# A change to a kernel

A Trainium2 kernel in raw Bass. Each change is traced through the code before it is run; then its result is given, and at the end why.

## The inputs

From the reference program:

~~~python
D_MODEL = 1024
BATCH = 1
SEQ = 512
DEPTH = 1
D_SSM = 512
SSM_GROUP = 16
N_SSM_GROUPS = D_SSM // SSM_GROUP
SSM_STATE = 64
D_ATTN = 512
HEAD_DIM = 64
N_HEADS = D_ATTN // HEAD_DIM
D_MIX = D_SSM + D_ATTN
D_IN = D_SSM + 3 * D_ATTN
MOBA_BLOCK = 256
MOBA_TOPK = 3
Q_CHUNK = 32
N_BUCKETS = 32
MAX_DISTANCE = 128
N_MEM = 256
X_HEADS = 4
X_HEAD_DIM = 128
D_X = X_HEADS * X_HEAD_DIM
D_FF = 2816
CONV_W = 3
EPS = 1e-6
NEG = -1e30
kernel_name = 'hybrid_s5_moba_memxattn_convffn'
~~~

The reference program's inputs, by name, type and shape:

~~~text
x: float32 [1, 512, 1024]
mem: float32 [1, 256, 1024]
norm_mix: float32 [1, 1024]
w_in: float32 [1, 1024, 2048]
attn_qn: float32 [1, 64]
attn_kn: float32 [1, 64]
ssm_lam_re: float32 [1, 32, 64]
ssm_lam_im: float32 [1, 32, 64]
ssm_log_step: float32 [1, 32]
ssm_b_re: float32 [1, 32, 64, 16]
ssm_b_im: float32 [1, 32, 64, 16]
ssm_c_re: float32 [1, 32, 16, 64]
ssm_c_im: float32 [1, 32, 16, 64]
ssm_d: float32 [1, 512]
ssm_w_glu: float32 [1, 512, 512]
ssm_b_glu: float32 [1, 512]
gnorm_ssm: float32 [1, 512]
gnorm_attn: float32 [1, 512]
w_out: float32 [1, 1024, 1024]
rel_bias: float32 [32, 8]
norm_xattn: float32 [1, 1024]
norm_mem: float32 [1, 1024]
x_wq: float32 [1, 1024, 512]
x_wkv: float32 [1, 1024, 1024]
x_wo: float32 [1, 512, 1024]
x_qn: float32 [1, 128]
x_kn: float32 [1, 128]
norm_ffn: float32 [1, 1024]
ffn_w_up: float32 [1, 1024, 5632]
ffn_conv_w: float32 [1, 3, 1, 5632]
ffn_conv_b: float32 [1, 5632]
ffn_w_down: float32 [1, 2816, 1024]
~~~

## The kernel

This version passes the check below. Parts that the changes do not touch are left out, as marked.

~~~python
import math
from contextlib import ExitStack
import numpy as np
import concourse.bass as bass
from concourse import mybir
T = 512
TT = T // 128
D = 1024
KD = D // 128
DS = 512
G, CG, NS = 32, 16, 64
GP = G // 2
H, HD = 8, 64
M = 256
MT = M // 128
# ... lines 16 to 20 left out
NB, MAXD = 32, 128
L = 8
NC = T // L
QG = 8
NQ = G // QG
QP = QG // 2
# ... lines 27 to 30 left out
COL = {}
_at = 0
for _n, _k in GAINS:
    COL[_n] = _at
    _at += _k
NG = _at
U_SSM, U_Q, U_K, U_V, U_MK, U_GLU = 0, 4, 8, 12, 16, 20
# ... lines 38 to 54 left out
    half = NB // 2
# ... lines 56 to 66 left out
def layer(nc, A, out):
    f32, f32r = mybir.dt.float32, mybir.dt.float32r
    ALU, ACT, AX = mybir.AluOpType, mybir.ActivationFunctionType, mybir.AxisListType
    scr_u = nc.dram_tensor("scr_u", (DS, L, NC), f32).ap()
# ... lines 71 to 74 left out
    with ctx:
        def sb(name, shape, dt=f32):
            return ctx.enter_context(nc.sbuf_tensor(name, shape, dt))
        def sem(name):
            return ctx.enter_context(nc.semaphore(name))
        wring = sb("wring", [128, 4, 2, 1024], f32r)
        xs = sb("xs", [128, 2, KD, T], f32r)
        bs = sb("bs", [128, 2, 2048], f32r)
# ... lines 83 to 86 left out
        relb = sb("relb", [NB + 1, H])
        gcol = sb("gcol", [128, NG])
# ... lines 89 to 92 left out
        pw = sb("pw", [128, 2, GP, L + 1])
# ... lines 94 to 99 left out
        quart = sb("quart", [128, 1])
        F = sb("F", [128, 4096 + 12416 + 2048 + 2048 + 2048 + 4096])
        def region(at, *dims):
            n = int(np.prod(dims))
            v = F[:, at:at + n]
            if len(dims) == 1:
                return v
            names = "abcd"[:len(dims)]
            return v.rearrange(f"p ({' '.join(names)}) -> p {' '.join(names)}",
# ... lines 109 to 119 stand in the diff
        zb = region(R0 + 7424, 2, QP, NC)
        dtmp = region(R0 + 7936, 4, QP, NC)
        ptmp = region(R0 + 8960, 2, 576)
# ... lines 123 to 130 left out
        mkrow = region(R0 + 4096, MT, 512)
        kxT = region(R0 + 5120, XH, M)
        xv = region(R0 + 6144, MT, 512)
# ... lines 134 to 136 left out
        uT = region(R1, NQ, T)
# ... lines 138 to 141 left out
        qk = region(R1 + 2048, TT, 512)
# ... lines 143 to 146 left out
        vrow = region(R1 + 4096, TT, 512)
# ... lines 148 to 153 left out
        head_sq = {"q": qz_odd, "k": kT}
        xr = region(R2, TT, D)
        cv = region(R2, 4, T)
        memr = mrow.rearrange("p (t d) -> p t d", t=MT)
# ... lines 158 to 162 left out
        mem_in, conv_in = sem("mem_in"), sem("conv_in")
# ... lines 164 to 170 stand in the diff
        h_in, gffn_in = sem("h_in"), sem("gffn_in")
# ... lines 172 to 181 left out
        act_hi, act_lo = sem("act_hi"), sem("act_lo")
# ... lines 183 to 185 left out
        xn_ready = sem("xn_ready")
        xr_ready, x2r_ready = sem("xr_ready"), sem("x2r_ready")
        nrow_in, lre_ready = sem("nrow_in"), sem("lre_ready")
        stp_ready, sa_ready, mag_ready = sem("stp_ready"), sem("sa_ready"), sem("mag_ready")
# ... lines 190 to 196 stand in the diff
        logit_ready, pv_done = sem("logit_ready"), sem("pv_done")
# ... lines 198 to 201 left out
        def use(bank, name):
            uses[name] = (bank, fills[bank])
            fills[bank] += 1
        def plan():
            use(4, "nmix"); use(5, "lam")
            for b in range(4):
# ... lines 208 to 232 stand in the diff
                use(7, f"pv{t}")
            use(0, "mk0"); use(1, "mk1")
# ... lines 235 to 263 left out
        DONE = {m: f"u{m}" for m in range(4)}
# ... lines 265 to 274 left out
        def fill(pe, name, r=0):
            bank, n = uses[name]
            if n > 0:
                pe.wait_ge(bank_free[bank], r + n)
            return pb[bank]
        def filled(ins, name):
            ins.then_inc(bank_full[uses[name][0]], 1)
        def read(eng, name, r=0):
            bank, n = uses[name]
            eng.wait_ge(bank_full[bank], r + (n + 1))
            return pb[bank]
        def drained(ins, name):
            ins.then_inc(bank_free[uses[name][0]], 1)
        def after_drain(eng, name, r=0):
            bank, n = uses[name]
            eng.wait_ge(bank_free[bank], r + (n + 1))
# ... lines 291 to 360 left out
        def load_chunk(eng, c, r=0):
            if c >= 2:
                eng.wait_ge(hi_done, r * 4 + 2 * (c - 1))
                eng.wait_ge(lo_done, r * 4 + 2 * (c - 1))
            src = chunk_src(c, r)
            eng.dma_start(raw[:, c % 2, :].rearrange("p (k n) -> p k n", k=src.shape[1]), src)\
               .then_inc(raw_in[c % 2], 16)
# ... lines 368 to 373 left out
        def split_hi(act, u, r=0):
# ... lines 375 to 388 left out
        def split_lo(dve, u, r=0):
            dve.wait_ge(hi_done, r * 4 + (u + 1))
            g = unit_gain(u)
            if g is None:
                ins = nc.vector.tensor_tensor(w_unit(u, 1), raw_unit(u), w_unit(u, 0).bitcast(f32), ALU.subtract)
            else:
                for k in range(2):
                    ins = nc.vector.scalar_tensor_tensor(
                        out=w_unit(u, 1)[:, k, :], in0=raw_unit(u)[:, k, :], scalar=gcol[:, g + k:g + k + 1],
                        in1=w_unit(u, 0)[:, k, :].bitcast(f32), op0=ALU.mult, op1=ALU.subtract)
            ins.then_inc(lo_done, 1)
# ... lines 400 to 408 left out
        EV = [("x", TT, D), ("mem", MT, D), ("q", TT * H, HD), ("k", TT * H, HD), ("mk", MT * XH, XD),
              ("ss", TT, DS), ("ya", TT, DS), ("x2", TT, D)]
        EV += [(f"qx{t}", XH, XD) for t in range(TT)] + [(f"x3{t}", 1, D) for t in range(TT)]
        EVN = {n: i for i, (n, _, _) in enumerate(EV)}
        EVC, at = {}, 0
# ... lines 414 to 418 left out
        rs = sb("rs", [128, at])
# ... lines 420 to 426 left out
        hbglu = sb("hbglu", [128, 4])
# ... lines 428 to 438 left out
        def _(sync):
# ... lines 440 to 456 left out
            for name, k in GAINS:
# ... lines 458 to 464 left out
                else:
                    sync.dma_start(grow[r:r + k, :], src.rearrange("(a n) -> a n", n=128)).then_inc(gain_in, 16)
                    n_gain += 1
            assert n_gain == N_GAIN
            for t in range(MT):
                sync.dma_start(memr[:, t, :], A["mem"][0, t * 128:(t + 1) * 128, :]).then_inc(mem_in, 16)
# ... lines 471 to 474 left out
            sync.dma_start(crow[44:88, 1, :], A["ffn_conv_b"][0].rearrange("(a n) -> a n", n=128)).then_inc(conv_in, 16)
# ... lines 476 to 488 stand in the diff
                if q == 0:
                    sync.wait_ge(zero_ok, 1)
                else:
                    read(sync, f"yo{q - 1}")
                for d in range(L):
                    sync.dma_start(toep[d * CG:(d + 1) * CG, :, (L - 1 - d) * CG:],
                                   kt[0:CG, :, 0:(d + 1) * CG]).then_inc(t_in[q], 16)
            def y_back(q):
                after_drain(sync, f"yo{q}")
                sync.dma_start(scr_y[q].rearrange("p g k -> p (g k)"), yb).then_inc(sy_out[q], 16)
                sync.wait_ge(sy_out[q], 16)
                if q >= 1:
                    sync.wait_ge(zz_ready, q)
                v = scr_y[q].rearrange("(j c) g k -> g c j k", c=CG)
# ... lines 503 to 529 stand in the diff
                sync.dma_start(hres[:, t, :], A["x"][0, t * 128:(t + 1) * 128, :]).then_inc(h_in, 16)
            for c in range(12, U_UP // 2):
                load_chunk(sync, c)
                if c == U_XQ // 2 + 1:
                    sync.wait_ge(logit_ready, TT * H)
                    sync.dma_start(gffn, A["norm_ffn"].to_broadcast([128, D])).then_inc(gffn_in, 16)
# ... lines 536 to 549 left out
        def _(pool):
            n_step = [0]
            def link(ins):
                n_step[0] += 1
                ins.then_inc(pool_step, 1)
                pool.wait_ge(pool_step, n_step[0])
            def mul(o, a, b):
                return nc.gpsimd.tensor_tensor(o, a, b, ALU.mult)
            def cmul(o_re, o_im, a_re, a_im, b_re, b_im, t1, t2, sign=ALU.add):
                mul(t1, a_re, b_re)
                link(mul(t2, a_im, b_im))
                link(nc.gpsimd.tensor_tensor(o_re, t1, t2, ALU.subtract))
                mul(t1, a_re, b_im)
                link(mul(t2, a_im, b_re))
                return nc.gpsimd.tensor_tensor(o_im, t1, t2, sign)
            nc.gpsimd.memset(gq[:, :], 0.0).then_inc(gq_zero, 1)
            link(nc.gpsimd.memset(ident[:, :], 0.0))
            nc.gpsimd.affine_select(out=ident[:, :], in_=ident[:, :], compare_op=ALU.not_equal,
                                    fill=1.0, base=0, pattern=[[-1, 128]], channel_multiplier=1)\
# ... lines 569 to 572 left out
            def view(t, *dims):
                n = int(np.prod(dims))
# ... lines 575 to 589 stand in the diff
                return nc.gpsimd.tensor_scalar(o, a, s1, s2, o1, o2)
            c = lambda i: sp[:, i, :]
            ab_re, ab_im, a_im = pw[:, 0, :, 1], pw[:, 1, :, 1], lam[:, GP:2 * GP]
            pool.wait_ge(lre_ready, 1)
            pool.wait_ge(stp_ready, 1)
            mul(c(3), c(11), c(2)).then_inc(sa_ready, 1)
# ... lines 596 to 605 left out
            pool.wait_ge(sin_ready, 1)
# ... lines 607 to 613 stand in the diff
            mul(c(17), ab_im, c(11))
            link(mul(c(18), c(14), a_im))
# ... lines 616 to 621 left out
            t1, t2 = view(ptmp[:, 0, :], GP, CG), view(ptmp[:, 1, :], GP, CG)
# ... lines 623 to 626 left out
            def pow_event(i):
                name, w, _ = EV[i]
# ... lines 629 to 636 stand in the diff
                t1, t2 = view(ptmp[:, 0, :], QP, L, CG), view(ptmp[:, 1, :], QP, L, CG)
                p = [pw[:, i, g0:g0 + QP, 0:L].unsqueeze(3).to_broadcast(shape) for i in range(2)]
                b = [bb[:, i, g0:g0 + QP, :].unsqueeze(2).to_broadcast(shape) for i in range(2)]
                o = [view(w1p[q][:, i, :], QP, L, CG) for i in range(2)]
                cmul(o[0], o[1], p[0], p[1], b[0], b[1], t1, t2).then_inc(w1p_ready, 1)
                pool.wait_ge(w1p_ready, q + 1)
            def ca_table(q):
                g0 = q * QP
                if q == 0:
                    after_drain(pool, "cr")
# ... lines 647 to 650 left out
                t1, t2 = view(ptmp[:, 0, :], QP, L + 1, CG), view(ptmp[:, 1, :], QP, L + 1, CG)
# ... lines 652 to 659 left out
                link(mul(t2, c_im, p[0]))
                nc.gpsimd.tensor_tensor(o[1], t1, t2, ALU.subtract).then_inc(ca_ready, 1)
# ... lines 662 to 675 stand in the diff
                pool.wait_ge(gelu_ready, q + 1)
# ... lines 677 to 690 left out
        def _(act):
            n_step = [0]
            def link(ins):
                n_step[0] += 1
                ins.then_inc(act_step, 1)
                act.wait_ge(act_step, n_step[0])
            def A_(o, i, f, **k):
                return nc.scalar.activation(o, i, f, **k)
            def inv_root(name):
                act.wait_ge(ms_ready, EVN[name] + 1)
                w = EV[EVN[name]][1]
                link(A_(rt[:, 0, 0:w], ev(ms, name), ACT.Ln))
                A_(ev(rs, name), rt[:, 0, 0:w], ACT.Exp, scale=-0.5).then_inc(rs_ready, 1)
# ... lines 704 to 734 left out
            act.wait_ge(mem_in, 16 * MT)
            for t in range(MT):
                row_square(act, "mem", t, memr[:, t, :])
            for i, name in enumerate(("cr", "cm")):
                p = read(act, name)
                for half in range(2):
                    rows = slice(half * NS, (half + 1) * NS)
                    src = p[rows, :].rearrange("p (a b c) -> p a b c", b=2, c=CG)[:, :, half, :]
                    ins = A_(cmat[rows, i], src, ACT.Copy)
                    if i == 0:
# ... lines 745 to 753 stand in the diff
            act.wait_ge(gq_zero, 1)
            after_drain(act, "par")
            for b in range(2):
                rows = slice(b * HD, (b + 1) * HD)
                c = COL["attn_qn"]
# ... lines 759 to 773 stand in the diff
                if q >= 2:
# ... lines 775 to 780 stand in the diff
                    evac(f"k{n}{q}", kt[0:CG].rearrange("p (a b) n -> p a b n", b=2)[:, :, b, :],
                         lambda p: p[0:CG, :].rearrange("p (a n) -> p a n", a=QP))
            def y_out(q):
                if q >= 1:
                    act.wait_ge(sy_out[q - 1], 16)
                for b, n in enumerate("eo"):
                    drained(A_(yb.rearrange("p (a b k) -> p a b k", b=2, k=NC)[:, :, b, :],
                               read(act, f"y{n}{q}")[:, 0:QP * NC].rearrange("p (a k) -> p a k", a=QP), ACT.Copy),
                            f"y{n}{q}")
# ... lines 790 to 847 stand in the diff
                tile_hi(f"ya{t}", xs[:, 0, 4:8, t * 128:(t + 1) * 128])
# ... lines 849 to 860 left out
            for s in range(TT * H):
# ... lines 862 to 865 left out
                if s in SPLIT_AT:
                    split_hi(act, SPLIT_AT[s])
# ... lines 868 to 875 stand in the diff
                        act.wait_ge(hb_ready, 1)
                    drained(A_(sg[:, m, :], read(act, f"z{m}")[:, :], ACT.Tanh, scale=0.5, bias=hbglu[:, m:m + 1]), f"z{m}")
                if s - 3 in GLU_AT:
                    c = GLU_AT.index(s - 3)
                    act.wait_ge(y2_ready, c + 1)
                    A_(sg[:, c, :], uT[:, c, :], ACT.Square).then_inc(ysq_ready, 1)
                if s in YA_AT:
                    ya_square(YA_AT.index(s))
# ... lines 884 to 891 stand in the diff
                                   ACT.Copy, scale=gcol[:, COL["x_kn"]:COL["x_kn"] + 1]), f"kx{i}")
                if s in (16, 17):
                    for c in (2 * (s - 16), 2 * (s - 16) + 1):
                        act.wait_ge(y2_ready, c + 1)
                        g = COL["gnorm_ssm"] + c
                        A_(to_tokens(xs[:, 0, c, :]), uT[:, c, :].rearrange("p (i k) -> p i k", i=L),
                           ACT.Copy, scale=gcol[:, g:g + 1]).then_inc(act_hi, 1)
# ... lines 899 to 990 left out
        def _(dve):
            n_step, n_hi = [0], [0]
            def link(ins):
                n_step[0] += 1
                ins.then_inc(dve_step, 1)
                dve.wait_ge(dve_step, n_step[0])
            V = nc.vector
            def tt(o, a, b, op):
                return V.tensor_tensor(o, a, b, op)
# ... lines 1000 to 1003 left out
            def lo_of(src, hi, lo, g=1.0):
                n_hi[0] += 1
                dve.wait_ge(act_hi, n_hi[0])
                return stt(lo, src, g, hi.bitcast(f32), ALU.mult, ALU.subtract)
# ... lines 1008 to 1010 left out
            def root(name, ready=None):
                w = EV[EVN[name]][1]
                if name == "q" or name == "k":
                    dve.wait_ge(rs_ready, EVN[name] - EVN["q"] + 1)
                else:
                    dve.wait_ge(pow_ready, EVN[name] + 1 if EVN[name] < EVN["q"] else EVN[name] - 1)
# ... lines 1017 to 1021 left out
                if ready is None:
# ... lines 1023 to 1039 stand in the diff
                    link(V.reduce_sum(sq[:, c:c + heads], sqr.rearrange("p (h n) -> p h n", h=heads), AX.X))
                mean_sq(name)
            def head_rows(name, src, tiles, heads, width):
                root(name)
                for t in tiles:
                    c = EVC[name] + (t - tiles[0]) * heads
                    v = src[:, t, :].rearrange("p (h n) -> p h n", h=heads)
                    tt(v, v, rs[:, c:c + heads].unsqueeze(2).to_broadcast([128, heads, width]), ALU.mult)\
                        .then_inc(xn_ready, 1)
# ... lines 1049 to 1058 left out
            def x_half_lo(half, ds):
                for d in ds:
# ... lines 1061 to 1064 left out
                    ins = lo_of(p[:, d % 2 * 256:d % 2 * 256 + 256], xs[:, 0, d, at], xs[:, 1, d, at],
                                nmix[:, d:d + 1])
                    if d % 2 == 1:
                        drained(ins, f"x{'ac'[half]}{d // 2}")
            def turn_step():
# ... lines 1070 to 1072 left out
                link(V.tensor_scalar_add(c(21), c(20), 96.0))
                link(V.tensor_scalar_sub(c(21), c(21), 96.0))
# ... lines 1075 to 1081 stand in the diff
                    link(tt(tb, c(22).unsqueeze(2).to_broadcast(shape), steps, ALU.mult))
# ... lines 1083 to 1099 left out
            V.tensor_scalar_min(c(11), lam[:, 0:GP], -1e-4).then_inc(lre_ready, 1)
# ... lines 1101 to 1107 left out
            link(tt(c(12), c(12), c(23), ALU.add))
# ... lines 1109 to 1123 stand in the diff
            after_drain(dve, "xb")
            by_step = lambda a: a.rearrange("p (k i) -> p i k", i=L)
            def u_evac(m):
                p = read(dve, f"u{m}")
                drained(tt(uT[:, m, :].rearrange("p (i k) -> p i k", i=L), by_step(p[:, :]), by_step(xbc), ALU.mult),
                        f"u{m}")
# ... lines 1130 to 1186 stand in the diff
                stt(uT[:, q, :], uT[:, q, :], g, yst, ALU.mult, ALU.add).then_inc(zz_ready, 1)
            def transposed(pre, dst, gain, scale, tiles=range(TT)):
                for t in tiles:
# ... lines 1190 to 1215 stand in the diff
            split_lo(dve, 19)
            dve.wait_ge(far_zero, 1)
            dve.wait_ge(bias_in, 16)
            def normalise(bank, l0, heads, width, t):
                p = read(dve, bank)
                link(V.reciprocal(rl[:, 0:heads], lsum[:, l0:l0 + heads]))
                drained(tt(yrow[:, t, :].rearrange("p (h n) -> p h n", h=heads),
# ... lines 1223 to 1225 left out
            def tile_lo(name, hi, lo, last=True):
                ins = lo_of(read(dve, name)[:, :].rearrange("p (a n) -> p a n", a=4), hi, lo)
# ... lines 1228 to 1430 left out
        def _(pe):
            def mm(o, l, r, start=True, stop=True):
                return nc.tensor.matmul(o, l, r, start=start, stop=stop)
            def tr(o, i):
                return nc.tensor.transpose(o, i, ident[0:i.shape[0], 0:i.shape[0]])
# ... lines 1436 to 1468 left out
            def proj(u, u0, pre):
                rows_unit(u, u0, 4, x_tile, TT, names(pre, TT))
# ... lines 1471 to 1535 left out
            pe.wait_ge(relb_in, 32)
# ... lines 1537 to 1550 stand in the diff
                    p = fill(pe, f"w1{n}{q}")
# ... lines 1552 to 1557 stand in the diff
                    at = slice(a * (L + 1) * CG, a * (L + 1) * CG + L * CG)
                    for part in range(2):
                        for b in range(2):
                            rows = slice(b * NS, (b + 1) * NS)
                            last = mm(p[b][0:CG, a * 128:(a + 1) * 128], bb[rows, part, q * QP + a, :],
                                      ca[rows, q % 2, part, at], part == 0, part == 1)
# ... lines 1564 to 1570 stand in the diff
                    p = fill(pe, f"v{n}{q}")
                    for g in range(QG):
                        rows, gp = slice(g % 2 * NS, g % 2 * NS + NS), g // 2
                        last = mm(p[rows, gp * NC:(gp + 1) * NC],
                                  w1[:, q % 2, i, gp * 128 + g % 2 * NS:gp * 128 + g % 2 * NS + NS],
                                  ub[:, q * QG + g, :])
# ... lines 1577 to 1583 stand in the diff
                        g = 2 * a + b
                        mm(p[b][:, a * NC:(a + 1) * NC], toep[:, g, :], ub[:, q * QG + g, :], True, False)
                    at = slice((a * (L + 1) + 1) * CG, (a + 1) * (L + 1) * CG)
                    for part in range(2):
                        for b in range(2):
                            rows = slice(b * NS, (b + 1) * NS)
# ... lines 1590 to 1593 left out
            def head_transposes(pre, base, src, tiles=TT):
                for t in range(tiles):
                    pe.wait_ge(xn_ready, base + t + 1)
                    p = fill(pe, f"{pre}{t}")
# ... lines 1598 to 1630 stand in the diff
                n = (qt + 1) * 128
# ... lines 1632 to 1649 left out
            for t in range(TT):
# ... lines 1651 to 1657 stand in the diff
                p = fill(pe, f"z{m}")
# ... lines 1659 to 1691 left out
                    rows_unit(U_MK + MK_AT.index(s), U_MK, 4, m_tile, MT, names("mk", MT))
# ... lines 1693 to 1697 left out
                    rows_unit(U_MV + MV_AT.index(s), U_MV, 4, m_tile, MT, names("mv", MT))
# ... lines 1699 to 1886 left out
~~~

## The check

Each version is built for the chip and then run in the instruction-level simulator with its race detector on. The run must end, and the outputs must be finite and agree with the reference within bounds. A version can fail by a data race, a semaphore race, a deadlock, NaN or inf, wrong values, a read of memory that it has not written, or a refusal by the build. The simulator fills memory that was never written with NaN and refuses most reads of bytes that still belong to an earlier tile.

## Change 1, to the kernel above

~~~diff
--- before.py
+++ after.py
@@ -109,11 +109,11 @@
                                **{k: d for k, d in zip(names, dims)})
         ph = region(0, 2, GP, NC)
         w1 = region(2048, 2, 2, 512)
-        w1_turns = region(2048, 2, GP, NC)
         bias = region(0, H, 512)
         R0 = 4096
         ca = region(R0, 2, 2, QP * (L + 1) * CG)
         kt = region(R0 + 3328, QG, 128)
+        turn_at = [region(at, GP, NC) for at in (R0 + 1152, R0 + 3328)]
         toep = region(R0 + 4352, QG, 128)
         ub = region(R0 + 5376, G, NC)
         craw = region(R0 + 5376, 2, 4, 128)
@@ -164,7 +164,7 @@
         par_in, gain_in = sem("par_in"), sem("gain_in")
         c_in, b_in, relb_in = sem("c_in"), sem("b_in"), sem("relb_in")
         tab_out, scr_out, bias_in = sem("tab_out"), sem("scr_out"), sem("bias_in")
-        su_out, u_in = sem("su_out"), sem("u_in")
+        su0_out, su_out, u0_in, u_in = sem("su0_out"), sem("su_out"), sem("u0_in"), sem("u_in")
         t_in = [sem(f"t_in{q}") for q in range(NQ)]
         sy_out = [sem(f"sy_out{q}") for q in range(NQ)]
         y_in = [sem(f"y_in{q}") for q in range(NQ)]
@@ -190,7 +190,8 @@
         ang_ready, sin_ready = sem("ang_ready"), sem("sin_ready")
         den_ready, turn_ready, ph_ready = sem("den_ready"), sem("turn_ready"), sem("ph_ready")
         w1p_ready, ca_ready = sem("w1p_ready"), sem("ca_ready")
-        z_ready, zz_ready = sem("z_ready"), sem("zz_ready")
+        ab_ready, pw_ready, hsq_ready = sem("ab_ready"), sem("pw_ready"), sem("hsq_ready")
+        mem_ready, zz_ready = sem("mem_ready"), sem("zz_ready")
         gelu_ready, glu_in, hb_ready = sem("gelu_ready"), sem("glu_in"), sem("hb_ready")
         y2_ready, ysq_ready, ysum_ready = sem("y2_ready"), sem("ysq_ready"), sem("ysum_ready")
         ym_ready = sem("ym_ready")
@@ -208,25 +209,21 @@
                 use(b, f"xa{b}")
             for b in range(4):
                 use(4 + b, f"xc{b}")
-            use(4, "xb"); use(5, "par"); use(6, "cr"); use(7, "cm"); use(6, "relb")
+            use(6, "cr"); use(7, "cm"); use(4, "xb"); use(5, "par"); use(6, "relb")
             for m in range(4):
                 use(m, f"u{m}")
-            for i in range(4):
-                use(4 + i, f"m{i}")
-            def sa(q):
-                use(4, f"w1r{q}"); use(5, f"w1i{q}"); use(6, f"ka{q}"); use(7, f"kb{q}")
-            def sbq(q):
-                use(4, f"vr{q}"); use(5, f"vi{q}")
+            def four(pre):
+                for i in range(4):
+                    use(4 + i, f"{pre}{i}")
             for p in "qkv":
                 for t in range(TT):
                     use(t, f"{p}{t}")
-            sa(0); sbq(0); sa(1); use(6, "ye0"); use(7, "yo0"); sbq(1)
-            for t in range(TT):
-                use(4 + t, f"qt{t}")
-            sa(2); use(6, "ye1"); use(7, "yo1"); sbq(2); sa(3); use(6, "ye2"); use(7, "yo2"); sbq(3)
-            for t in range(TT):
-                use(4 + t, f"kt{t}")
-            use(6, "ye3"); use(7, "yo3")
+            for q in range(NQ):
+                use(4, f"w1r{q}"); use(5, f"w1i{q}"); use(4, f"vr{q}"); use(5, f"vi{q}")
+                use(6, f"ka{q}"); use(7, f"kb{q}")
+                if q != 1:
+                    four({0: "m", 2: "qt", 3: "kt"}[q])
+                use(6, f"ye{q}"); use(7, f"yo{q}")
             for s in range(TT * H):
                 use(3 + s % 3, f"sc{s}"); use(6, f"pt{s}")
             for t in range(TT):
@@ -476,13 +473,12 @@
             load_chunk(sync, 3)
             def u_write(q):
                 after_drain(sync, f"u{q}")
-                sync.dma_start(scr_u[q * 128:(q + 1) * 128].rearrange("p i k -> p (i k)"), uT[:, q, :]).then_inc(su_out, 16)
-            def u_read():
-                sync.wait_ge(su_out, 16 * NQ)
-                after_drain(sync, "cm")
+                sync.dma_start(scr_u[q * 128:(q + 1) * 128].rearrange("p i k -> p (i k)"), uT[:, q, :])\
+                    .then_inc(su_out if q else su0_out, 16)
+            def u_read(groups, done):
                 v = scr_u.rearrange("(g c) i k -> i c g k", c=CG)
                 for d in range(L):
-                    sync.dma_start(ub[d * CG:(d + 1) * CG, :, :], v[L - 1 - d]).then_inc(u_in, 16)
+                    sync.dma_start(ub[d * CG:(d + 1) * CG, groups, :], v[L - 1 - d][:, groups, :]).then_inc(done, 16)
             def t_load(q):
                 after_drain(sync, f"ka{q}")
                 after_drain(sync, f"kb{q}")
@@ -503,27 +499,29 @@
                 for g in range(QG):
                     sync.dma_start(yst[g * CG:(g + 1) * CG, :].rearrange("p (j k) -> p j k", j=L), v[g])\
                         .then_inc(y_in[q], 16)
-            for q in range(NQ):
+            u_write(0)
+            after_drain(sync, "cm")
+            sync.wait_ge(su0_out, 16)
+            u_read(slice(0, QG), u0_in)
+            for q in range(1, NQ):
                 u_write(q)
-            u_read()
             after_drain(sync, "relb")
             sync.dma_start(scr_t.rearrange("(h y) -> h y", h=H), yst[0:H, 0:384]).then_inc(tab_out, 16)
             t_load(0)
+            sync.wait_ge(su_out, 16 * (NQ - 1))
+            u_read(slice(QG, G), u_in)
             sync.wait_ge(tab_out, 16)
-            t_load(1)
-            y_back(0)
-            t_load(2)
-            y_back(1)
+            for q in range(NQ - 1):
+                y_back(q)
+                t_load(q + 1)
             sync.dma_start(scr_b.rearrange("(p n) -> p n", p=128),
                            scr_t.unsqueeze(0).to_broadcast([128, H * 384])).then_inc(scr_out, 16)
-            t_load(3)
-            y_back(2)
-            sync.wait_ge(z_ready, NQ)
+            after_drain(sync, f"vi{NQ - 1}")
             sync.wait_ge(scr_out, 16)
             skew = bass.AP(tensor=scr_b.tensor, offset=127,
                            ap=[[H * 384 - 1, 128], [384, H], [1, 256]])
             sync.dma_start(bias[:, :, 256:512], skew).then_inc(bias_in, 16)
-            y_back(3)
+            y_back(NQ - 1)
             load_chunk(sync, 11)
             sync.wait_ge(zz_ready, NQ)
             for t in range(TT):
@@ -575,15 +573,6 @@
                 names = "abcd"[:len(dims)]
                 return t[:, 0:n].rearrange(f"p ({' '.join(names)}) -> p {' '.join(names)}",
                                            **{k: d for k, d in zip(names, dims)})
-            def powers(tab, top):
-                m = 1
-                while m < top:
-                    k = min(m, top - m)
-                    t1, t2 = view(ptmp[:, 0, :], GP, k), view(ptmp[:, 1, :], GP, k)
-                    b = [tab[:, i, :, m:m + 1].to_broadcast([128, GP, k]) for i in range(2)]
-                    link(cmul(tab[:, 0, :, m + 1:m + 1 + k], tab[:, 1, :, m + 1:m + 1 + k],
-                              tab[:, 0, :, 1:1 + k], tab[:, 1, :, 1:1 + k], b[0], b[1], t1, t2))
-                    m *= 2
             def sub(o, a, b):
                 return nc.gpsimd.tensor_tensor(o, a, b, ALU.subtract)
             def ts(o, a, s1, s2, o1, o2):
@@ -607,7 +596,8 @@
             link(mul(c(9), c(10), c(10)))
             link(ts(c(9), c(9), -2.0, 1.0, ALU.mult, ALU.add))
             mul(ab_re, c(5), c(9))
-            link(mul(ab_im, c(5), c(8)))
+            mul(ab_im, c(5), c(8)).then_inc(ab_ready, 1)
+            pool.wait_ge(ab_ready, 1)
             link(sub(c(14), ab_re, ones[:, 0:1].to_broadcast([128, GP])))
             mul(c(15), c(14), c(11))
             mul(c(16), ab_im, a_im)
@@ -629,8 +619,7 @@
                 pool.wait_ge(ms_ready, i + 1)
                 nc.gpsimd.tensor_tensor(ev(rs, name), ev(ms, name), mhalf[:, 0:w], ALU.pow).then_inc(pow_ready, 1)
             pow_event(EVN["x"])
-            powers(pw, L)
-            pow_event(EVN["mem"])
+            pool.wait_ge(pw_ready, 1)
             def w1p_table(q):
                 g0 = q * QP
                 shape = [128, QP, L, CG]
@@ -662,14 +651,16 @@
                 pool.wait_ge(ca_ready, q + 1)
             w1p_table(0)
             ca_table(0)
+            pow_event(EVN["mem"])
             pool.wait_ge(sq_done, TT)
             read(pool, "xc3")
             w1p_table(1)
+            pool.wait_ge(ph_ready, 1)
             ca_table(1)
             w1p_table(2)
+            ca_table(2)
             read(pool, "m3")
             w1p_table(3)
-            ca_table(2)
             ca_table(3)
             after_drain(pool, "v3")
             for q in range(NQ):
@@ -745,9 +736,6 @@
                         ins = A_(cmat[rows, 2], src, ACT.Copy, scale=-1.0)
                 drained(ins, name)
             split_hi(act, U_Q + 1)
-            act.wait_ge(turn_ready, 1)
-            A_(ph[:, 1], w1_turns[:, 1], ACT.Sin, scale=-2 * math.pi)
-            A_(ph[:, 0], w1_turns[:, 0], ACT.Sin, scale=-2 * math.pi, bias=quart[:, 0:1]).then_inc(ph_ready, 1)
             p = read(act, "par")
             A_(gcol[:, :], p[:, 0:NG], ACT.Copy)
             drained(A_(ccol[:, :, :], p[:, 64:64 + 176].rearrange("p (a b) -> p a b", a=4), ACT.Copy), "par")
@@ -759,15 +747,6 @@
                 A_(gq[rows, b:b + 1], gcol[rows, c:c + 1], ACT.Copy, scale=HD ** -0.5).then_inc(gq_ready, 1)
             p = read(act, "relb")
             drained(A_(yst[0:H, 0:384], p[0:H, 0:384], ACT.Copy), "relb")
-            split_hi(act, U_Q + 2)
-            load_chunk(act, 4)
-            split_hi(act, U_Q + 3)
-            for i in range(4):
-                p = read(act, f"m{i}")
-                for j in range(2):
-                    c = COL["norm_mem"] + 2 * i + j
-                    A_(bs[:, 0, i * 512 + j * M:i * 512 + (j + 1) * M], p[:, j * M:(j + 1) * M], ACT.Copy,
-                       scale=gcol[:, c:c + 1]).then_inc(act_hi, 1)
             def evac(name, dst, src=lambda p: p[:, :]):
                 drained(A_(dst, src(read(act, name)), ACT.Copy), name)
             def weights_in(q):
@@ -775,6 +754,7 @@
                     read(act, f"vi{q - 2}")
                 evac(f"w1r{q}", w1[:, q % 2, 0, :])
                 evac(f"w1i{q}", w1[:, q % 2, 1, :])
+            def kernels_in(q):
                 if q >= 1:
                     act.wait_ge(t_in[q - 1], 16 * L)
                 for b, n in enumerate("ab"):
@@ -790,58 +770,83 @@
             def rows(name, dst):
                 for t in range(TT):
                     c = EVC["x"] + t
-                    p = read(act, f"{name}{t}")
-                    ins = A_(dst[:, t, :], p[:, :], ACT.Copy, scale=rs[:, c:c + 1])
-                    if name in head_sq:
-                        ins = A_(head_sq[name][:, t, :], p[:, :], ACT.Square, scale=rs[:, c:c + 1])
-                    drained(ins, f"{name}{t}")
+                    drained(A_(dst[:, t, :], read(act, f"{name}{t}")[:, :], ACT.Copy, scale=rs[:, c:c + 1]), f"{name}{t}")
+            def row_squares(name):
+                for t in range(TT):
+                    after_drain(act, f"{name}{t}")
+                    A_(head_sq[name][:, t, :], qk[:, t, :], ACT.Square).then_inc(hsq_ready, 1)
+            def m_hi():
+                for i in range(4):
+                    p = read(act, f"m{i}")
+                    for j in range(2):
+                        c = COL["norm_mem"] + 2 * i + j
+                        A_(bs[:, 0, i * 512 + j * M:i * 512 + (j + 1) * M], p[:, j * M:(j + 1) * M], ACT.Copy,
+                           scale=gcol[:, c:c + 1]).then_inc(act_hi, 1)
+            weights_in(0)
+            act.wait_ge(turn_ready, 1)
+            A_(ph[:, 1], turn_at[1], ACT.Sin, scale=-2 * math.pi)
+            A_(ph[:, 0], turn_at[0], ACT.Sin, scale=-2 * math.pi, bias=quart[:, 0:1]).then_inc(ph_ready, 1)
+            split_hi(act, 6)
+            load_chunk(act, 4)
+            act.wait_ge(ph_ready, 1)
+            kernels_in(0)
+            split_hi(act, 7)
             load_chunk(act, 5)
             split_hi(act, 8)
+            m_hi()
             split_hi(act, 9)
-            weights_in(0)
+            y_out(0)
+            weights_in(1)
+            split_hi(act, 10)
             load_chunk(act, 6)
-            split_hi(act, 10)
             after_drain(act, "u3")
             rows("q", qk)
+            kernels_in(1)
+            row_squares("q")
             split_hi(act, 11)
-            weights_in(1)
+            split_hi(act, 12)
+            load_chunk(act, 7)
             inv_root("q")
-            load_chunk(act, 7)
-            split_hi(act, 12)
-            y_out(0)
+            y_out(1)
+            weights_in(2)
             split_hi(act, 13)
+            split_hi(act, 14)
+            kernels_in(2)
+            load_chunk(act, 8)
+            rows("k", qk)
+            split_hi(act, 15)
             act.wait_ge(gq_ready, 2)
             for t in range(TT):
                 p = read(act, f"qt{t}")[:, :].rearrange("p (a b) -> p a b", a=4)
                 at = slice(t * 128, (t + 1) * 128)
                 A_(qz[0][:, :, at], p, ACT.Copy, scale=gq[:, 0:1])
                 drained(A_(qz[1][:, :, at], p, ACT.Copy, scale=gq[:, 1:2]), f"qt{t}")
-            weights_in(2)
-            load_chunk(act, 8)
-            split_hi(act, 14)
-            y_out(1)
-            rows("k", qk)
-            split_hi(act, 15)
+            row_squares("k")
+            split_hi(act, 16)
+            y_out(2)
             weights_in(3)
             inv_root("k")
             load_chunk(act, 9)
-            split_hi(act, 16)
-            y_out(2)
             split_hi(act, 17)
+            kernels_in(3)
+            load_chunk(act, 10)
+            split_hi(act, 18)
             for t in range(TT):
                 c = COL["attn_kn"]
                 drained(A_(kT[:, :, t * 128:(t + 1) * 128], read(act, f"kt{t}")[:, :].rearrange("p (a b) -> p a b", a=4),
                            ACT.Copy, scale=gcol[:, c:c + 1]), f"kt{t}")
-            load_chunk(act, 10)
-            split_hi(act, 18)
+            rows("v", vrow)
             y_out(3)
             def gelu(q):
                 act.wait_ge(zz_ready, q + 1)
                 A_(uT[:, q, :], uT[:, q, :], ACT.Gelu_apprx_tanh).then_inc(gelu_ready, 1)
             for q in range(3):
                 gelu(q)
-            rows("v", vrow)
             split_hi(act, 19)
+            def mem_rows(name, dst):
+                for t in range(MT):
+                    c = EVC["mem"] + t
+                    drained(A_(dst[:, t, :], read(act, f"{name}{t}")[:, :], ACT.Copy, scale=rs[:, c:c + 1]), f"{name}{t}")
             def tile_hi(name, dst):
                 A_(dst, read(act, name)[:, :].rearrange("p (a n) -> p a n", a=4), ACT.Copy).then_inc(act_hi, 1)
             def ya_hi(t):
@@ -868,8 +873,8 @@
                 if s == 5:
                     gelu(3)
                 if s == 7:
-                    evac("mk0", mkrow[:, 0, :])
-                    evac("mk1", mkrow[:, 1, :])
+                    act.wait_ge(mem_ready, 1)
+                    mem_rows("mk", mkrow)
                 if s - 1 in GLU_AT:
                     m = GLU_AT.index(s - 1)
                     if m == 0:
@@ -884,8 +889,7 @@
                 if s - 1 in YA_AT:
                     ya_hi(YA_AT.index(s - 1))
                 if s == 20:
-                    evac("mv0", xv[:, 0, :])
-                    evac("mv1", xv[:, 1, :])
+                    mem_rows("mv", xv)
                 if s == 22:
                     for i in range(2):
                         drained(A_(kxT[:, 2 * i:2 * i + 2, :].rearrange("p h m -> p (h m)"), read(act, f"kx{i}")[:, :],
@@ -1023,17 +1027,14 @@
                     link(last)
                 else:
                     last.then_inc(ready, 1)
-            def scale_rows(name, dst, src, tiles):
-                for t in range(tiles):
-                    c = EVC[name] + t
-                    V.tensor_scalar_mul(dst[:, t, :], src[:, t, :], rs[:, c:c + 1]).then_inc(xn_ready, 1)
             def head_event(name, src, tiles, heads, pre):
                 for t in tiles:
-                    after_drain(dve, f"{pre}{t}")
                     at = t - tiles[0]
                     if name in head_sq:
+                        dve.wait_ge(hsq_ready, TT * (name == "k") + t + 1)
                         sqr = head_sq[name][:, t, :]
                     else:
+                        after_drain(dve, f"{pre}{t}")
                         sqr = sqr_late
                         link(tt(sqr, src[:, t, :], src[:, t, :], ALU.mult))
                     c = EVC[name] + at * heads
@@ -1075,7 +1076,7 @@
                 link(tt(c(22), c(20), c(21), ALU.subtract))
             shape = [128, GP, NC]
             steps = kidx[:, :].unsqueeze(1).to_broadcast(shape)
-            ta, tb, tc = w1_turns[:, 0], w1_turns[:, 1], ph[:, 0]
+            ta, tb, tc = turn_at[0], turn_at[1], ph[:, 0]
             def turns(step):
                 if step == 0:
                     tt(ta, c(21).unsqueeze(2).to_broadcast(shape), steps, ALU.mult)
@@ -1109,15 +1110,30 @@
             V.reciprocal(c(12), c(12)).then_inc(den_ready, 1)
             x_half_lo(1, HIGH)
             split_lo(dve, 2)
+            dve.wait_ge(ab_ready, 1)
+            for m in (1, 2, 4):
+                t = [turn_at[0][:, :, i * 4:i * 4 + m] for i in range(4)]
+                b = [pw[:, i, :, m:m + 1].to_broadcast([128, GP, m]) for i in range(2)]
+                a = [pw[:, i, :, 1:1 + m] for i in range(2)]
+                tt(t[0], a[0], b[0], ALU.mult)
+                tt(t[1], a[1], b[1], ALU.mult)
+                tt(t[2], a[0], b[1], ALU.mult)
+                link(tt(t[3], a[1], b[0], ALU.mult))
+                tt(pw[:, 0, :, m + 1:2 * m + 1], t[0], t[1], ALU.subtract)
+                last = tt(pw[:, 1, :, m + 1:2 * m + 1], t[2], t[3], ALU.add)
+                if m < 4:
+                    link(last)
+                else:
+                    last.then_inc(pw_ready, 1)
             dve.wait_ge(ang_ready, 1)
             turn_step()
             split_lo(dve, 3)
-            turns(0)
             dve.wait_ge(sq_done, TT)
             mean_sq("x")
+            dve.wait_ge(pw_ready, 1)
+            turns(0)
+            root("x", xr_ready)
             turns(1)
-            root("x", xr_ready)
-            turns(2)
             split_lo(dve, U_Q)
             p = read(dve, "xb")
             drained(V.tensor_copy(xbc, p[:, :]), "xb")
@@ -1130,57 +1146,51 @@
             u_evac(0)
             u_evac(1)
             u_evac(2)
+            turns(2)
+            u_evac(3)
+            turns(3)
+            split_lo(dve, 5)
             dve.wait_ge(sq_done, TT + MT)
             mean_sq("mem")
-            turns(3)
-            split_lo(dve, U_Q + 1)
-            root("mem")
-            scale_rows("mem", memr, memr, MT)
-            u_evac(3)
-            after_drain(dve, "par")
-            b = COL["ssm_b_glu"]
-            V.tensor_scalar_mul(hbglu[:, :], gcol[:, b:b + 4], 0.5).then_inc(hb_ready, 1)
-            split_lo(dve, U_Q + 2)
-            split_lo(dve, U_Q + 3)
-            for i in range(4):
-                p = read(dve, f"m{i}")
-                dve.wait_ge(act_hi, n_hi[0] + 2)
-                for j in range(2):
-                    cc = COL["norm_mem"] + 2 * i + j
-                    at = slice(i * 512 + j * M, i * 512 + (j + 1) * M)
-                    ins = lo_of(p[:, j * M:(j + 1) * M], bs[:, 0, at], bs[:, 1, at], gcol[:, cc:cc + 1])
-                drained(ins, f"m{i}")
+            split_lo(dve, 6)
+            def m_lo():
+                for i in range(4):
+                    p = read(dve, f"m{i}")
+                    dve.wait_ge(act_hi, n_hi[0] + 2)
+                    for j in range(2):
+                        cc = COL["norm_mem"] + 2 * i + j
+                        at = slice(i * 512 + j * M, i * 512 + (j + 1) * M)
+                        ins = lo_of(p[:, j * M:(j + 1) * M], bs[:, 0, at], bs[:, 1, at], gcol[:, cc:cc + 1])
+                    drained(ins, f"m{i}")
             def scan(q):
                 if q == 0:
                     dve.wait_ge(ph_ready, 1)
                 else:
-                    dve.wait_ge(z_ready, q)
-                if q >= 1:
+                    after_drain(dve, f"vi{q - 1}")
                     read(dve, f"yo{q - 1}")
-                vr = read(dve, f"vr{q}")[:, 0:QP * NC].rearrange("p (g k) -> p g k", g=QP)
-                vi = read(dve, f"vi{q}")[:, 0:QP * NC].rearrange("p (g k) -> p g k", g=QP)
                 co, si = (ph[:, i, q * QP:(q + 1) * QP, :] for i in range(2))
-                t = [dtmp[:, i] for i in range(4)]
-                zr, zi = zb[:, 0], zb[:, 1]
-                tt(t[0], vr, co, ALU.mult)
-                drained(tt(t[3], vr, si, ALU.mult), f"vr{q}")
-                tt(t[1], vi, si, ALU.mult)
-                drained(tt(t[2], vi, co, ALU.mult), f"vi{q}")
-                after_drain(dve, f"vr{q}")
-                after_drain(dve, f"vi{q}")
-                tt(zr, t[0], t[1], ALU.add)
-                link(tt(zi, t[2], t[3], ALU.subtract))
+                n = QP * NC
+                def quad(bank, half):
+                    return bank[:, half * n:(half + 1) * n].rearrange("p (g k) -> p g k", g=QP)
+                br, bi = read(dve, f"vr{q}"), read(dve, f"vi{q}")
+                r0, r1, i0, i1 = quad(br, 0), quad(br, 1), quad(bi, 0), quad(bi, 1)
+                tt(r1, r0, co, ALU.mult)
+                tt(dtmp[:, 0], i0, si, ALU.mult)
+                tt(dtmp[:, 1], r0, si, ALU.mult)
+                link(tt(i0, i0, co, ALU.mult))
+                tt(r1, r1, dtmp[:, 0], ALU.add)
+                link(tt(i0, i0, dtmp[:, 1], ALU.subtract))
                 for g in range(QP):
                     decay = sp[:, 6, q * QP + g:q * QP + g + 1].to_broadcast([128, NC])
-                    V.tensor_tensor_scan(t[0][:, g, :], decay, zr[:, g, :], 0.0, ALU.mult, ALU.add)
-                    last = V.tensor_tensor_scan(t[1][:, g, :], decay, zi[:, g, :], 0.0, ALU.mult, ALU.add)
+                    V.tensor_tensor_scan(i1[:, g, :], decay, r1[:, g, :], 0.0, ALU.mult, ALU.add)
+                    last = V.tensor_tensor_scan(r0[:, g, :], decay, i0[:, g, :], 0.0, ALU.mult, ALU.add)
                 link(last)
-                tt(t[2], t[0], co, ALU.mult)
-                link(tt(t[3], t[1], si, ALU.mult))
-                link(tt(zr, t[2], t[3], ALU.subtract))
-                tt(t[2], t[0], si, ALU.mult)
-                link(tt(t[3], t[1], co, ALU.mult))
-                tt(zi, t[2], t[3], ALU.add).then_inc(z_ready, 1)
+                tt(r1, i1, co, ALU.mult)
+                tt(dtmp[:, 2], r0, si, ALU.mult)
+                tt(dtmp[:, 3], r0, co, ALU.mult)
+                link(tt(i1, i1, si, ALU.mult))
+                drained(tt(zb[:, 0], r1, dtmp[:, 2], ALU.subtract), f"vr{q}")
+                drained(tt(zb[:, 1], i1, dtmp[:, 3], ALU.add), f"vi{q}")
             def skip_in(q):
                 dve.wait_ge(y_in[q], 16 * QG)
                 g = gcol[:, COL["ssm_d"] + q:COL["ssm_d"] + q + 1]
@@ -1190,26 +1200,32 @@
                     p = read(dve, f"{pre}{t}")
                     drained(ts(dst[:, :, t * 128:(t + 1) * 128], p[:, :].rearrange("p (a b) -> p a b", a=4),
                                gcol[:, COL[gain]:COL[gain] + 1], scale, ALU.mult, ALU.mult), f"{pre}{t}")
+            scan(0)
+            split_lo(dve, 7)
+            after_drain(dve, "par")
+            b = COL["ssm_b_glu"]
+            V.tensor_scalar_mul(hbglu[:, :], gcol[:, b:b + 4], 0.5).then_inc(hb_ready, 1)
+            m_lo()
             split_lo(dve, 8)
             split_lo(dve, 9)
+            root("mem", mem_ready)
             split_lo(dve, 10)
-            scan(0)
+            scan(1)
+            split_lo(dve, 11)
             head_event("q", qk, range(TT), H, "q")
-            split_lo(dve, 11)
+            split_lo(dve, 12)
+            skip_in(0)
             head_rows("q", qk, range(TT), H, HD)
-            split_lo(dve, 12)
-            scan(1)
             split_lo(dve, 13)
-            skip_in(0)
             split_lo(dve, 14)
             scan(2)
+            split_lo(dve, 15)
+            skip_in(1)
             head_event("k", qk, range(TT), H, "k")
-            split_lo(dve, 15)
+            split_lo(dve, 16)
             head_rows("k", qk, range(TT), H, HD)
-            skip_in(1)
-            split_lo(dve, 16)
+            split_lo(dve, 17)
             scan(3)
-            split_lo(dve, 17)
             skip_in(2)
             split_lo(dve, 18)
             V.memset(bias[:, :, 0:256], 0.0).then_inc(far_zero, 1)
@@ -1537,14 +1553,14 @@
             pe.wait_ge(relb_ok, 1)
             p = fill(pe, "relb")
             filled(mm(p[0:H, 0:384], relb[:, :], qk[0:NB + 1, 3, 0:384]), "relb")
-            def transposes(pre, count, base, src, tiles=TT):
-                pe.wait_ge(xn_ready, base)
-                for d in range(count):
-                    p = fill(pe, f"{pre}{d}")
-                    for t in range(tiles):
-                        last = tr(p[:, t * 128:(t + 1) * 128], src(d, t))
-                    filled(last, f"{pre}{d}")
-            transposes("m", 4, MT, lambda i, j: memr[:, j % 2, (2 * i + j // 2) * 128:(2 * i + j // 2 + 1) * 128])
+            def m_transposes():
+                pe.wait_ge(mem_in, 16 * MT)
+                for i in range(4):
+                    p = fill(pe, f"m{i}")
+                    for j in range(4):
+                        at = slice((2 * i + j // 2) * 128, (2 * i + j // 2 + 1) * 128)
+                        last = tr(p[:, j * 128:(j + 1) * 128], memr[:, j % 2, at])
+                    filled(last, f"m{i}")
             def weights_in(q):
                 pe.wait_ge(w1p_ready, q + 1)
                 for i, n in enumerate("ri"):
@@ -1552,6 +1568,7 @@
                     for g in range(QP):
                         last = tr(p[:, g * 128:(g + 1) * 128], w1p[q][:, i, g * 128:(g + 1) * 128])
                     filled(last, f"w1{n}{q}")
+            def kernels_in(q):
                 pe.wait_ge(ca_ready, q + 1)
                 p = [fill(pe, f"k{n}{q}") for n in "ab"]
                 for a in range(QP):
@@ -1564,7 +1581,7 @@
                             if a == QP - 1 and part == 1:
                                 filled(last, f"k{'ab'[b]}{q}")
             def states_in(q):
-                pe.wait_ge(u_in, 16 * L)
+                pe.wait_ge(u_in if q else u0_in, 16 * L)
                 after_drain(pe, f"w1r{q}")
                 after_drain(pe, f"w1i{q}")
                 for i, n in enumerate("ri"):
@@ -1577,7 +1594,8 @@
                     filled(last, f"v{n}{q}")
             def outputs(q):
                 pe.wait_ge(t_in[q], 16 * L)
-                pe.wait_ge(z_ready, q + 1)
+                after_drain(pe, f"vr{q}")
+                after_drain(pe, f"vi{q}")
                 p = [fill(pe, f"y{n}{q}") for n in "eo"]
                 for a in range(QP):
                     for b in range(2):
@@ -1598,33 +1616,36 @@
                     for a in range(4):
                         last = tr(p[:, a * 128:(a + 1) * 128], src[:, t, a * 128:(a + 1) * 128])
                     filled(last, f"{pre}{t}")
+            def states(q):
+                states_in(q)
+                kernels_in(q)
+            weights_in(0)
             proj(4, U_Q, "q")
+            states(0)
             proj(5, U_Q, "q")
-            weights_in(0)
+            m_transposes()
             proj(6, U_Q, "q")
-            states_in(0)
+            outputs(0)
+            weights_in(1)
             proj(7, U_Q, "q")
-            weights_in(1)
+            states(1)
             proj(8, U_K, "k")
-            outputs(0)
-            states_in(1)
             proj(9, U_K, "k")
-            N0 = MT
-            head_transposes("qt", N0, qk)
+            outputs(1)
             weights_in(2)
             proj(10, U_K, "k")
-            outputs(1)
-            states_in(2)
+            states(2)
             proj(11, U_K, "k")
-            weights_in(3)
+            head_transposes("qt", 0, qk)
             proj(12, U_V, "v")
             outputs(2)
-            states_in(3)
+            weights_in(3)
             proj(13, U_V, "v")
-            head_transposes("kt", N0 + TT, qk)
+            states(3)
             proj(14, U_V, "v")
+            head_transposes("kt", TT, qk)
+            proj(15, U_V, "v")
             outputs(3)
-            proj(15, U_V, "v")
             def scores(s):
                 qt, h = s // H, s % H
                 p = fill(pe, f"sc{s}")
@@ -1651,7 +1672,7 @@
                 after_drain(pe, f"qt{t}")
                 after_drain(pe, f"kt{t}")
                 after_drain(pe, f"v{t}")
-            NMK = N0 + 2 * TT + MT
+            NMK = 2 * TT + MT
             def glu_tile(m):
                 u, at = U_GLU + m // 2, slice(m % 2 * 128, m % 2 * 128 + 128)
                 pe.wait_ge(lo_done, u + 1)
~~~

### Trace

1. Hunks in order.
 - Regions: `w1_turns` is removed. `turn_at` is two [GP, NC] views at R0+1152 and R0+3328.
 - Semaphores: `su0_out`, `u0_in`, `ab_ready`, `pw_ready`, `hsq_ready` and `mem_ready` are added; `z_ready` is gone.
 - Plan: the order of bank uses on banks 4–7 is rewritten per q.
 - Sync queue: u write/read is split into group 0 and the rest; the `t_load`/`y_back` order changes; the bias DMA waits on `vi3`.
 - Pool: `powers` is removed, `ab_ready` is added, and the w1p/ca/pow order changes.
 - ACT: the Sin calls, `m_hi`, `rows`, `row_squares`, `kernels_in` and the whole schedule move. `mem_rows` scales mk and mv.
 - DVE: the power loop, `turns`, an in-place PSUM `scan` and a new schedule. `scale_rows` is removed.
 - PE: `m_transposes`, `kernels_in` split from `weights_in`, a new schedule, and xn bases 0 and TT.

2. Plan against PE order, bank 4. The plan gives w1r0, vr0, m0, w1r1, vr1, w1r2, vr2, qt0, w1r3, vr3, kt0. PE issues `weights_in(0)`, `states(0)`, `m_transposes()`, `weights_in(1)`, `states(1)`, `weights_in(2)`, `states(2)`, qt, `weights_in(3)`, `states(3)`, kt: the same list. Bank 6: ka0, m2, ye0, ka1, ye1, ka2, qt2, ye2, ka3, kt2, ye3, again as PE issues them. Moving cr/cm ahead of xb/par changes no per-bank count. The fill numbers agree.

3. `turn_at`. `ca` is 2·2·576 = 2304 words at R0, so `ca[:, 1]` is R0+1152..2304, and turn_at[0] (1024 words) lies inside it. turn_at[1] is exactly `kt`, R0+3328..4352. Can a table writer arrive early? `ca_table(0)` uses ca[0]; `ca_table(1)` follows `pool.wait_ge(ph_ready, 1)`; `kernels_in(0)` on ACT follows `act.wait_ge(ph_ready, 1)`. Closed for these users; other tenants of R0 are in omitted lines.

4. Power loop. m = 1, 2, 4 writes columns 2, 3–4, 5–8 from columns 1..m times column m, which are the right exponents. `ab_ready` rides on the second Pool product, and the Pool tables wait on `pw_ready`. The scratch columns i*4..i*4+m do not overlap. The values are right.

5. u split. `u0_in` gets 8·16 = 128 = 16·L, and so does `u_in`. `su_out` needs 48 from three writes, matching `16 * (NQ - 1)`. Group 0 of `ub` overlaps `craw`, and `after_drain(sync, "cm")` precedes the read. PE waits on `u0_in` for q = 0 and on `u_in` otherwise. Closed.

6. `scan`. QP·NC = 256, so r0 and r1 are the two halves of bank 4, i0 and i1 those of bank 5. Each instruction has at most one PSUM tensor input: `tt(r1, r0, co, ...)` has co in SBUF, `tt(r1, r1, dtmp[:, 0], ...)` has dtmp in SBUF, and the scans pair an SBUF decay with PSUM. The PSUM page allows fp32 VectorE writes there, and r1 and i1 are written before they are read. `tt(i0, i0, co)` overwrites i0 after `dtmp[:, 0]` read it two instructions earlier with no wait; i1 has the same shape later. The Trainium skill states strict FIFO for VectorE and a measured hazard for read-after-write, but does not settle how the check treats this reuse. It stays a possible fault. Bank 4 is released by the zb[0] instruction, after the linked last reads of r0; bank 5 by the zb[1] instruction.

7. mem path. `memr` is now transposed unscaled, and `mem_rows` multiplies each token row by its rs column after the projection, which is linear, so the result is the same. ACT waits for `mem_ready` before mk, and mv comes later on that queue. `m_hi` gives 8 act_hi increments and `m_lo` consumes 8 in the same place. Pool's `read(pool, "m3")` still precedes `w1p_table(3)`.

8. Early schedule, looking for a cycle. ACT `load_chunk(act, 5)` needs lo_done 8, i.e. DVE `split_lo(dve, 7)` after `scan(0)`; that needs ph_ready (already given on ACT) and v0 (proj(4), w1r0/w1i0 drained, u0_in). Then m, outputs(0), `y_out(0)`, `weights_in(1)`, and `rows("q", qk)` after proj(7). PE proj(8) needs the q banks drained, which `rows("q", qk)` does. `load_chunk(act, 7)` needs lo_done 12, given by DVE `split_lo(dve, 11)` after `scan(1)`. No cycle in this stretch.

9. `qk` between q and k. `rows("q", qk)` writes q rows; DVE `head_rows("q", qk, ...)` scales them in place and increments xn_ready to 4; PE `head_transposes("qt", 0, qk)` reads them; `rows("k", qk)` then reuses the same buffer. What makes the k write wait for the transposes? The ACT order is now:
`kernels_in(2)`, `load_chunk(act, 8)`, `rows("k", qk)`, `split_hi(act, 15)`, then the reads of `qt{t}`.
Before the change, the qt reads stood ahead of `rows("k", qk)`, so qt's full banks proved that PE had read qk. That order is inverted here.

10. Search for another edge. Inside `rows`, the only wait is `read(act, f"{name}{t}")`, on bank_full of bank t for k{t}. K units are 8–11, so k{t} becomes full in `proj(11, U_K, "k")`. PE order is `proj(11, U_K, "k")`, then `head_transposes("qt", 0, qk)`. So k0 full is signalled before PE issues the first qt transpose. `load_chunk(act, 8)` waits for hi_done and lo_done 14; DVE `split_lo(dve, 13)` follows `head_rows("q", ...)`, so the write comes after DVE's scaling, but that says nothing about PE's reads. `kernels_in(2)` waits for ka2/kb2, filled in `states(2)`, before proj(10). None of these is later than the qt transposes.

11. By hand, t = 0. PE completes k0's last matmul and bank_full[0] rises. ACT may then copy scaled k rows into `qk[:, 0, :]`. PE still has the rest of proj(11) before it transposes `qk[:, 0, 0:128]`. For t = 3, k3 full ends proj(11) and ACT writes `qk[:, 3, :]` while PE may be at qt0..qt3. No semaphore orders any of the four pairs, and `fill(pe, "qt0")` waits only on bank 4 being free. If ACT goes first, the q operands become unnormalised k rows.

12. Could a hang precede it? For `rows("k", qk)` to run, ACT needs y_out(1), w1r2, ka2 and lo_done 14. outputs(1) needs t_in[1], from `t_load(1)` after `y_back(0)`; `scan(1)` is done by then; ca_ready 3 follows Pool `ca_table(2)`. `inv_root("q")` precedes, so DVE can finish `head_rows` and `split_lo(dve, 13)`. The point is reached.

13. Remaining places. `y_back(1)` follows `skip_in(0)`; `yst` is reused after `tab_out`. The bias DMA over ph and w1 waits for vi3 drained, after scan(3) and the last w1 reads. `row_squares("k")` comes after the qt evacuation, and bases 0 and TT match head_rows with scale_rows gone. None closes the gap in step 10.

14. Ranking. The ACT write of k rows into `qk` against PE's reads of normalised q rows is unordered on every schedule. The PSUM reuse in `scan` is only a possible fault. With the race detector on, the forecast is a data race on `qk`; without it the scores would be wrong.

Verdict before the run: it fails with a data race (chance of passing: 4 in 100).

### Result

The version failed with a data race.

~~~text
RaceCondition: Single-core race (core 0)
READ(F) without proper synchronization with prior op WRITE(F) which is Activation instruction #98, but this READ is only synchronized with Activation instructions through #94.
Prior Instruction I-751 : ACT Activation wait:S[bank_full0]>=4 out=[dt.float32@F_set+18560:[[26752, 128], [1, 512]]] in=[dt.float32@pb0_set:[[512, 128], [1, 512]], 0, dt.float32@rs_set:[[110, 128], [1, 1]], 0] func=ActivationFunctionType.Copy  update:S[bank_free0]++1
Current Instruction I-3540 :  PE Matmult wait:S[bank_free4]>=10 out=[dt.float32@pb4_set:[[512, 128], [1, 128]]] in=[dt.float32@ident_set:[[128, 128], [1, 128]], dt.float32@F_set+18560:[[26752, 128], [1, 128]]] start_tensor_calc=True stop_tensor_calc=True is_transpose=True tile_size=(128, 128) tile_position=(0, 0) 
  Fi
~~~

## Trying a fix

Steps 9 to 11 found it. I-751, waiting bank_full0>=4, is the k0 copy into `qk`, which starts at the printed offset 18560; I-3540, waiting bank_free4>=10, is the first qt0 transpose. The message breaks off after that.

~~~diff
--- before.py
+++ after.py
@@ -814,5 +814,4 @@
             kernels_in(2)
             load_chunk(act, 8)
-            rows("k", qk)
             split_hi(act, 15)
             act.wait_ge(gq_ready, 2)
@@ -822,4 +821,5 @@
                 A_(qz[0][:, :, at], p, ACT.Copy, scale=gq[:, 0:1])
                 drained(A_(qz[1][:, :, at], p, ACT.Copy, scale=gq[:, 1:2]), f"qt{t}")
+            rows("k", qk)
             row_squares("k")
             split_hi(act, 16)
~~~

ACT now reads all four full qt banks before any k row lands in `qk`, so the PE reads are ordered first. PE fills qt after `proj(11)` and before `proj(12)` needs the k banks free, and `split_hi(act, 15)` still precedes the loop, so no cycle appears. Counts are unchanged. A later fault hidden so far, in left-out lines or in the end of the schedule, is the main risk. Chance of passing: 77 in 100.

The patched version passed the check.

The run confirms the cure: all four qt banks must be full before ACT writes a k row, and the simulator accepts the schedule. The patched version was not run on a chip. It gives up the k copy's place ahead of the qt evacuations. A wait for `qt3` alone before `rows("k", qk)` would also order the reads, since PE's matmuls complete in program order; no run tested that.

## Why change 1 failed

The deciding rule is the code's semaphore order: a write into a reused buffer must wait for something that follows the last read of the old contents on another engine. Before the change ACT's `read(act, f"qt{t}")` stood ahead of `rows("k", qk)` and supplied that wait.

The Trainium skill's architecture page says engines run in parallel and unsynchronised access to one memory is a real hazard, so a chip could transpose k rows as q.

The trace in hindsight. Steps 9 to 11 decided it.

Step 10 is false in "filled in `states(2)`, before proj(10)": PE runs `proj(10, U_K, "k")`, then `states(2)`, then `proj(11, U_K, "k")`. The conclusion stands, since `states(2)` still precedes the qt transposes.

Step 11's "PE still has the rest of proj(11)" rests on `rows_unit`, which is left out. Step 3 leaves other tenants of R0 open for the same reason.

The doubt of step 6, the in-place reuse of i0 and i1 in `scan`, was left as it was by the patch. The patched version passed with it, so the simulator accepts it; the passing run does not settle what a chip does.

To carry over. When a schedule change moves the refill of a shared buffer, check that the refilling engine still first waits for something that follows the last read of the old contents on the other engine, here a bank filled by that read.
